# A change to a kernel

A Trainium2 kernel in raw Bass. Each change is traced through the code before it is run; then its result is given, and at the end why.

## The inputs

From the reference program:

~~~python
D_MODEL = 1024
BATCH = 1
SEQ = 1024
DEPTH = 2
GRID_W = 64
HEAD_DIM = 64
BLOCK = 128
A_HEADS = 8
A_KV = 2
B_HEADS = 8
B_KV = 2
WINDOW = 128
C_HEADS = 16
NA_ROWS = 8
NA_COLS = 16
MEM_LEN = 256
M_HEADS = 4
M_HEAD_DIM = 128
MEM_W = M_HEADS * M_HEAD_DIM
REL_BUCKETS = 32
REL_MAX_DIST = 128
ROPE_THETA = 10000.0
EPS = 1e-6
MIX_EVEN = A_HEADS * HEAD_DIM + B_HEADS * HEAD_DIM + MEM_W
MIX_ODD = C_HEADS * HEAD_DIM + MEM_W
SPLIT_EVEN = [A_HEADS * HEAD_DIM, A_KV * HEAD_DIM, A_KV * HEAD_DIM,
              B_HEADS * HEAD_DIM, B_KV * HEAD_DIM, B_KV * HEAD_DIM,
              MEM_W, MIX_EVEN]
SPLIT_ODD = [C_HEADS * HEAD_DIM, C_HEADS * HEAD_DIM, C_HEADS * HEAD_DIM,
             MEM_W, MIX_ODD]
IN_EVEN = sum(SPLIT_EVEN)
IN_ODD = sum(SPLIT_ODD)
N_EVEN = (DEPTH + 1) // 2
N_ODD = DEPTH // 2
DEPTH_2 = 1
N_MIXERS = 4
POOL_WINDOWS = (2, 4, 8, 16)
POOL_GROUP = D_MODEL // len(POOL_WINDOWS)
S5_GROUP = 16
S5_GROUPS = D_MODEL // S5_GROUP
S5_STATE = 64
def setup_inputs(seed=0):
    out = dict(first_inputs(seed))
    for name, value in second_inputs(seed + 1).items():
        if name != "x":
            out[name + "_2"] = value
    return out
def setup_inputs(seed=0):
    import zlib
    import numpy as np
    out = dict(_drawn_inputs(seed))
    spreads = {}
    factors = {'norm_gain': 5.195,
     'mem_norm_gain': 8.0,
     'q_norm_a': 8.0,
     'k_norm_a': 8.0,
     'sink_b': 8.0,
     'rel_bias': 3.097,
     'norm_mix_g_2': 4.008,
     'norm_ffn_g_2': 4.763,
     'pool_b_2': 6.988,
     'ffn_conv_b_2': 8.0}
    for name, (base, spread) in spreads.items():
        noise = np.random.default_rng([zlib.crc32(name.encode()), seed]).standard_normal(out[name].shape)
        drawn = base * np.exp(spread * noise) if base else spread * noise
        out[name] = __import__('jax').numpy.asarray(drawn.astype(out[name].dtype))
    for name, factor in factors.items():
        out[name] = (out[name] * factor).astype(out[name].dtype)
    return out
~~~

## The kernel

This version passes the check below. Parts that the changes do not touch are left out, as marked.

~~~python
import math
from contextlib import ExitStack
import numpy as np
import concourse.bass as bass
from concourse import mybir
F = mybir.dt.float32
R = mybir.dt.float32r
ALU = mybir.AluOpType
ACT = mybir.ActivationFunctionType
AX = mybir.AxisListType
S = 1024
DM = 1024
# ... lines 13 to 23 left out
B_S, B_PT, B_O, B_X = 2, 4, 6, 7
# ... lines 25 to 27 left out
        self.sem, self.n = sem, 0
    def add(self, k=1):
        self.n += k
        return self.n
# ... lines 32 to 34 left out
    def wait_ge(self, signal, value):
        if value > self.met.get(id(signal), 0):
            self.met[id(signal)] = value
            self.e.wait_ge(signal.sem, value)
class Half:
    def __init__(self, first, tiles, n, width, bank, last, rhs, kind, to):
        self.first, self.tiles, self.n, self.width, self.bank = first, tiles, n, width, bank
        self.last, self.rhs, self.kind, self.to = last, rhs, kind, to
        self.k0 = [sum(tiles[:j]) for j in range(len(tiles))]
        self.no = self.ea = self.ed = self.va = self.vd = self.vt = self.vp = 0
class Norm:
    def __init__(self, src, n, stat, base, bank, second=None):
        self.src, self.n, self.stat, self.base, self.bank, self.second = src, n, stat, base, bank, second
# ... lines 48 to 50 left out
        self.nd, self.nh, self.lo = [0] * 8, [0] * 8, [0] * 8
        self.col = self.ring = self.dst = None
        self.before = []
class Chunk:
    def __init__(self, no, layer, i, kind, j, q_slot, kv_slot, keys, wants, slots, wide, bias, sink):
        self.no, self.layer, self.i, self.kind, self.j = no, layer, i, kind, j
        self.q_slot, self.kv_slot, self.keys, self.wants = q_slot, kv_slot, keys, wants
        self.n_slots, self.cols = slots
        self.wide, self.bias, self.sink = wide, bias, sink
        self.mem = kind == "m"
        self.nh = 1 if self.mem else 2
        self.gate = [0, 0]
# ... lines 63 to 67 left out
        self.c, self.pp, self.h, self.x, self.t, self.no = c, pp, h, x, 2 * pp + x, no
        self.kt0, self.nk = c.keys(self.t)
        self.banks = [B_S, B_S + 1] if self.nk > 512 else [B_S + self.t % 2]
        self.cut = self.nk // 2 if self.nk > 512 else self.nk
        self.mx = self.rec = self.sink = self.turned = 0
        self.slot = 0
class Job:
    def __init__(self, c, pp, h, s0, s1):
        self.c, self.pp, self.h, self.scores = c, pp, h, (s0, s1)
        self.span = [range(c.keys(t)[0], c.keys(t)[0] + c.keys(t)[1] // 128) for t in (2 * pp, 2 * pp + 1)]
        both = [k for k in self.span[0] if k in self.span[1]]
        blocks = [(k, (0, 1)) for k in both]
        blocks += [(k, (0,)) for k in self.span[0] if k not in both] + [(k, (1,)) for k in self.span[1] if k not in both]
        self.banks, used = [[]], 0
        for k, who in blocks:
# ... lines 83 to 92 left out
        self.c, self.pp, self.no, self.fin, self.yc, self.pv, self.rec = c, pp, no, fin, yc, pv, rec
# ... lines 94 to 97 left out
        self.hi, self.xb, self.lo = pa + 1, pa + 2, pp + 1
# ... lines 99 to 103 left out
    def __init__(self, kind, j, base, g0, g1, first, tiles, halves=(0, 1)):
        self.halves = halves
        self.kind, self.j, self.base, self.g0, self.g1, self.first, self.tiles = kind, j, base, g0, g1, first, tiles
        self.k0 = [sum(tiles[:i]) for i in range(len(tiles))]
        self.mm = [0, 0]
def build(nc, d):
    ctx = ExitStack()
    with ctx:
# ... lines 112 to 117 left out
        YB = sb("YB", [128, 256])
        WR = sb("WR", [128, NRAW, 512])
        WS = sb("WS", [128, NSPL, 2, 256], R)
# ... lines 121 to 126 stand in the diff
        EO = sb("EO", [128, 3072])
        ID = sb("ID", [128, 128])
# ... lines 129 to 142 left out
        PS = ctx.enter_context(nc.psum_tensor("PS", [128, 8, 512], F))
# ... lines 144 to 163 left out
        def q_at(slot, part, a=0, b=S):
            o = slot * 2048 + part * 1024
            return QKV[:, o + a:o + b]
        def k_at(slot, x, part, a=0, b=S):
            o = 4096 + slot * 6144 + 2048 * x + 1024 * part
            return QKV[:, o + a:o + b]
        def v_at(slot):
            o = 4096 + slot * 6144 + 4096
            return QKV[:, o:o + 2048]
# ... lines 173 to 185 left out
        d_skew = [signal(f"d_skew{i}") for i in range(2)]
        d_y = [signal(f"d_y{i}") for i in range(2)]
        d_ys = [signal(f"d_ys{i}") for i in range(3)]
        d_edge = [signal(f"d_edge{i}") for i in range(2)]
        d_bias, d_tab, d_out, d_mkv = (signal(n) for n in ("d_bias", "d_tab", "d_out", "d_mkv"))
        s_init = signal("s_init")
        s_whi, s_wlop, s_wlov, s_wused = (signal(n) for n in ("s_whi", "s_wlop", "s_wlov", "s_wused"))
        s_mm, s_ea, s_ed, s_flip, s_rs = (signal(n) for n in ("s_mm", "s_ea", "s_ed", "s_flip", "s_rs"))
        s_score, s_mx, s_exp, s_sink, s_rec = (signal(n) for n in ("s_score", "s_mx", "s_exp", "s_sink", "s_rec"))
        s_turn, s_pth, s_ptl, s_pv = (signal(n) for n in ("s_turn", "s_pth", "s_ptl", "s_pv"))
        s_spread, s_yc, s_fin = (signal(n) for n in ("s_spread", "s_yc", "s_fin"))
        s_sq, s_acc, s_sums, s_var, s_pow, s_bcast = (signal(n) for n in ("s_sq", "s_acc", "s_sums", "s_var", "s_pow", "s_bcast"))
        s_nd, s_nh, s_nlp, s_nlv = (signal(n) for n in ("s_nd", "s_nh", "s_nlp", "s_nlv"))
        s_vec, s_vcopy = signal("s_vec"), signal("s_vcopy")
        s_cb, s_cbi = signal("s_cb"), signal("s_cbi")
        s_yh, s_ylp, s_ylv = signal("s_yh"), signal("s_ylp"), signal("s_ylv")
        s_pd, s_pp, s_pa, s_pm, s_px, s_hist = (signal(n) for n in ("s_pd", "s_pp", "s_pa", "s_pm", "s_px", "s_hist"))
        s_fm, s_fa, s_fd = (signal(n) for n in ("s_fm", "s_fa", "s_fd"))
        steps = []
# ... lines 205 to 211 stand in the diff
            for pieces, kn, n in us:
# ... lines 213 to 268 left out
        OPS = {"hl": (1, 1), "q": (2, 2), "k": (4, 4), "v": (1, 0), "rope": (1, 0), "gate": (1, 1), "x": (0, 1)}
        tasks, done, deferred, late = [], {}, [], []
# ... lines 271 to 282 stand in the diff
            if h.kind in ("v", "rope"):
# ... lines 284 to 290 stand in the diff
            if h.kind == "gate":
                h.to[0].gate[h.n] = s_ed.n
# ... lines 293 to 296 left out
            if h.kind == "rope":
# ... lines 298 to 339 stand in the diff
                        step_deferred()
                        return True
                    return False
                at["gen"], at["piece"] = tasks[at["task"]][1](), 0
            at["piece"] += 1
            if next(at["gen"], "end") == "end":
# ... lines 346 to 365 stand in the diff
            w = min(width, 512)
            nh = width // w
            def half(n):
                h = Half(first, tiles, n, w, at["bank"] % 2, n == nh - 1 or only is not None, rhs, kind, to)
                if rhs[0] == "y":
                    h.y = {c: yp[c][n] for c in range(rhs[1], rhs[1] + sum(tiles))}
                at["bank"] += 1
# ... lines 373 to 380 stand in the diff
                    if n < nh - 1:
                        yield
            if apart:
                for n in range(nh):
                    tasks.append((f"{name}:{n}", lambda n=n: half(n), len(tiles)))
            elif only is not None:
                tasks.append((name, lambda: half(only), len(tiles)))
            else:
                tasks.append((name, gen, nh * len(tiles)))
        ys_after = [None, None, None]
# ... lines 391 to 475 left out
        def finish(c, pp):
            require(f"g{c.layer}{c.i}:{pp // 2}")
            f = Fin(c, pp, s_spread.add(), s_fin.n, s_yc.n, s_pv.n, c.rec[pp])
            s_fin.add(2 if c.mem else 4)
# ... lines 480 to 492 stand in the diff
        def finish_job(job, first=0):
            for i in range(first, len(job.banks)):
# ... lines 495 to 501 left out
        def drain():
# ... lines 503 to 506 left out
            for i in range(len(job.banks)):
# ... lines 508 to 516 stand in the diff
            if pend["slots"] != slots:
# ... lines 518 to 524 left out
            for pp in range(4):
                for h in range(c.nh):
# ... lines 527 to 532 left out
                        turn_job(job, i)
# ... lines 534 to 540 stand in the diff
                        values(job, i - 2)
# ... lines 542 to 546 left out
                    if job and finish_job(job, max(nb - 2, 0)):
                        finish(job.c, job.pp)
                    recip(s1)
# ... lines 550 to 556 stand in the diff
                mx_after[c.j % 2] = s_mx.n
        def gate_held():
            name, _, pieces = tasks[at["task"]]
# ... lines 560 to 597 stand in the diff
                proj(f"o{layer}{oc}0", [out_rows(oc, q) for q in (0, 1)], "x", (oc, None), ("y", 0), only=0)
            def first_rest(oc):
                proj(f"p{layer}{oc}0", [out_rows(oc, 2)], "x", (oc, None), ("y", 8), only=0)
            def second_out(oc):
                proj(f"o{layer}{oc}1", [out_rows(oc, q) for q in (0, 1, 2)], "x", (oc, None), ("y", 0), only=1)
            def last_chunk(att, upto, end, loads):
                left, loaded, owed = 16, 0, 0.0
                for _ in att:
                    while at["task"] < upto and not gate_held():
                        pump()
                    if at["task"] >= upto:
                        next(loads, None)
                        loaded += 1
                        if loaded > 4:
                            owed += (sum(t[2] for t in tasks[at["task"]:end]) - at["piece"]) / max(left, 1)
                            while owed >= 1 and at["task"] < end:
                                pump()
                                owed -= 1
# ... lines 616 to 645 stand in the diff
            rr = []
            for n in range(2):
                s_yh.add()
# ... lines 649 to 655 stand in the diff
        def rows_out(name, norm, oc, side):
            while name not in done:
# ... lines 658 to 660 left out
        sg_after = [None, None]
        ht_after = [None, None]
        def reload(layer):
            def gen():
                ht = (s_mm, s_mm.n)
                for c in range(11):
                    yp[c] = [None, None]
                order = [(n, c) for n in (0, 1) for c in range(8)] + [(n, c) for c in range(8, 11) for n in (0, 1)]
                for k, (n, c) in enumerate(order):
                    after = ht if c < 8 else (slot_free["Q0"] if c == 8 else slot_free["KV1"])
                    i = k % 3
                    flush_late()
                    landed = d_ys[i].add(16)
# ... lines 674 to 680 stand in the diff
            return gen()
        s8, sm = 0.125, 128 ** -0.5
        def even_layer(env):
            w = d["w_in_even"]
            kinds = [("m", j) for j in range(4)] + [("a", j) for j in range(4)] + [("b", j) for j in range(4)]
            def q_task(i):
                kind, j = kinds[i]
                key, slot = f"q0{i}", i % 2
# ... lines 689 to 703 stand in the diff
            def chunk_of(i):
# ... lines 705 to 710 left out
                def keys(t):
# ... lines 712 to 718 stand in the diff
            kinds = [("m", j) for j in range(4)] + [("c", j) for j in range(8)]
            def q_task(i, only=None):
                kind, j = kinds[i]
                key, slot = f"q1{i}", i % 2
                if kind == "m":
# ... lines 724 to 733 stand in the diff
            def chunk_of(i):
                kind, j = kinds[i]
                slot = i % 2
                if kind == "m":
# ... lines 738 to 744 stand in the diff
            put("bias load", j, x, s_mx.n)
# ... lines 746 to 763 left out
        for _ in close(mem_norm):
# ... lines 765 to 771 stand in the diff
                c0 = [(128 * h, 128)]
# ... lines 773 to 781 left out
        def first_norm():
            yield
            yield
            for c in range(8):
                for n in (0, 1):
                    square(x_norm[n], c, xt[c])
                    yield
            for n in (0, 1):
# ... lines 790 to 815 stand in the diff
            before = [(s_mx, s_mx.n), (s_ed, rope_end[1]), (s_flip, rope_end[0])]
# ... lines 817 to 827 left out
        def even_tail():
# ... lines 829 to 832 left out
            for oc in range(8):
                rows_out(f"o0{oc}1", l1[1], oc, side)
# ... lines 835 to 848 stand in the diff
        def mixed(n):
# ... lines 850 to 898 left out
        def pool_task(n, g):
            u = pool_first[n, g] = add_units([w_cols(d["pool_w"][g], 0, 2, [(0, 256)])])[0]
            def later(c, px):
                yield
                yield
                square(ffn[n], c, px)
                squared[n] += 1
            def gen():
                ahead(u)
                for o in range(2):
                    c = 2 * g + o
                    bank = at["bank"] % 2
                    at["bank"] += 1
                    pool_no[n, c] = s_pm.add()
# ... lines 913 to 919 stand in the diff
        half_free, half_no, tail_val = [0] * 4, [0], {}
        def half_task(j, base, n):
            p = Ffn("in", j, base, 0, 8, *add_units(in_units(d["ffn_in"], [(base + 128 * j, 128)])), halves=(n,))
            def leave_half():
                yield
                p.freed = s_fd.add(2 if n == 0 else 4)
                put("half conv", p, n)
                if base == 0:
                    return
                yield
                yield
                p.silu = s_fa.add()
                put("half silu", p, n)
                yield
                p.product = s_fd.add()
                half_free[p.val.buf] = p.product
                put("half product", p, n)
                yield
                p.hi = s_fa.add()
                put("half hi", p, n)
                yield
                half_free[p.buf] = s_fd.add()
                ut_at.setdefault(j, [0, 0])[n] = s_fd.n
                put("half lo", p, n)
            def gen():
# ... lines 945 to 961 left out
                if base == 0:
# ... lines 963 to 969 stand in the diff
                first_rest(oc)
# ... lines 971 to 993 left out
        def odd_tail():
# ... lines 995 to 1010 left out
            while pump():
# ... lines 1012 to 1019 stand in the diff
        val, buf_free, ut_free = None, [max(half_free[0:2]), 0, max(half_free[2:4]), 0], 0
        for no, p in enumerate(plan):
# ... lines 1022 to 1054 left out
        for i, (u, _, _) in enumerate(subs):
# ... lines 1056 to 1064 left out
        def tensor_program(e):
# ... lines 1066 to 1080 left out
            for kind, *of in steps:
# ... lines 1082 to 1149 left out
                elif kind == "turn":
                    job, i = of
                    pb = (job.nos[i] - 1) % 2
                    w.wait_ge(s_exp, job.scores[1].no)
                    w.wait_ge(*until[B_PT + pb])
# ... lines 1155 to 1160 left out
                elif kind == "values":
                    job, i = of
                    c, h, no = job.c, job.h, job.nos[i]
                    pb = (no - 1) % 2
# ... lines 1165 to 1187 stand in the diff
                    nh = f.c.nh
                    w.wait_ge(s_rec, f.rec)
# ... lines 1190 to 1266 left out
        def scalar_program(e):
# ... lines 1268 to 1271 left out
            for kind, *of in steps:
# ... lines 1273 to 1367 left out
                elif kind == "square":
# ... lines 1369 to 1371 left out
                    if after is not None:
                        w.wait_ge(*after)
                    if c == 0:
                        w.wait_ge(*prev)
                        a = 1024 * j + nm.base
                        act(PY[:, a:a + nm.n], nm.src(c), ACT.Square, scale=scale).then_inc(s_sq.sem, 1)
# ... lines 1378 to 1383 left out
                elif kind == "bias make":
                    j, x, mx, _, cb, _ = of
                    w.wait_ge(s_cb, cb)
                    w.wait_ge(s_mx, mx)
# ... lines 1388 to 1394 stand in the diff
                elif kind == "last y":
                    n, yh, lo, y, after = of
                    sl = slice(512 * n, 512 * n + 512)
                    w.wait_ge(s_fin, y)
                    w.wait_ge(*after)
                    act(y_at(11, 0)[:, sl], SG[:, sl]).then_inc(s_yh.sem, 1)
# ... lines 1401 to 1448 left out
        def vector_program(e):
# ... lines 1450 to 1468 left out
            for kind, *of in steps:
# ... lines 1470 to 1571 left out
                elif kind == "recip":
# ... lines 1573 to 1575 left out
                    w.wait_ge(s_exp, s.no)
# ... lines 1577 to 1582 left out
                elif kind == "turn":
# ... lines 1584 to 1586 left out
                    w.wait_ge(s_pth, no)
                    take(PT[:, pb, 1, 0:n], PS[:, B_PT + pb, 0:n], PT[:, pb, 0, 0:n]).then_inc(s_ptl.sem, 1)
                elif kind == "finish":
# ... lines 1590 to 1608 stand in the diff
                    acc = PY[:, a:a + nm.n]
# ... lines 1610 to 1612 left out
                elif kind == "sums":
# ... lines 1614 to 1617 left out
                    e.tensor_scalar(st[:, 0:nt], PS[:, B_X, 0:nt], 1.0 / DM, EPS, ALU.mult, ALU.add).then_inc(s_var.sem, 1)
# ... lines 1619 to 1650 left out
                elif kind == "window vectors":
                    for h in range(8):
                        w.wait_ge(s_vec, h + 1)
                        if h >= 2:
                            w.wait_ge(d_skew[h % 2], 16 * (h // 2))
                        e.tensor_copy(YS[:, h % 2, :], PS[:, h % 2, :]).then_inc(s_vcopy.sem, 1)
                elif kind == "bias make":
# ... lines 1658 to 1664 left out
                    w.wait_ge(d_edge[x], edge)
# ... lines 1666 to 1672 stand in the diff
                        e.tensor_tensor(y_at(c, 1)[:, sl], YS[:, i, :], f32(y_at(c, 0)[:, sl]), ALU.subtract).then_inc(s_ylv.sem, 1)
                elif kind == "last y":
                    n, yh, _, _, _ = of
                    sl = slice(512 * n, 512 * n + 512)
                    w.wait_ge(s_yh, yh)
                    e.tensor_tensor(y_at(11, 1)[:, sl], SG[:, sl], f32(y_at(11, 0)[:, sl]), ALU.subtract).then_inc(s_ylv.sem, 1)
                elif kind == "pool columns":
                    w.wait_ge(s_exp, of[0])
                    e.tensor_tensor(PSB[:, :], COL[:, C_POOLB:C_POOLB + 8], COL[:, C_POOLS:C_POOLS + 8], ALU.mult).then_inc(s_pd.sem, 1)
                    e.tensor_tensor(GFM, COL[:, C_FING:C_FING + 8], COL[:, C_MIXG:C_MIXG + 8], ALU.mult).then_inc(s_pd.sem, 1)
# ... lines 1683 to 1769 left out
        def gpsimd_program(e):
# ... lines 1771 to 1774 left out
            for kind, *of in steps:
# ... lines 1776 to 1795 left out
                elif kind == "nsplit lo":
                    nm, c = of
                    if c % 2 == 0:
# ... lines 1799 to 1805 stand in the diff
                        w.wait_ge(d_ys[i], landed)
                        e.tensor_tensor(y_at(c, 1)[:, sl], YS[:, i, :], f32(y_at(c, 0)[:, sl]), ALU.subtract).then_inc(s_ylp.sem, 1)
                elif kind == "block lo":
                    b, = of
                    sl = slice(512 * b.n, 512 * b.n + 512)
                    w.wait_ge(s_pa, b.hi)
# ... lines 1812 to 1822 left out
        def sync_program(e):
# ... lines 1824 to 1834 left out
            for kind, *of in steps:
# ... lines 1836 to 1862 left out
                elif kind == "window vectors":
                    for h in range(8):
                        w.wait_ge(s_vcopy, h + 1)
                        e.dma_start(d["bvec"][h, :].rearrange("(p n) -> p n", p=128), YS[:, h % 2, :]).then_inc(d_skew[h % 2].sem, 16)
                elif kind == "window load":
                    c, mx, flips, ropes = of
                    for i in (0, 1):
                        w.wait_ge(d_skew[i], 64)
                    w.wait_ge(s_vec, 8)
# ... lines 1872 to 1874 left out
                    for x in (0, 1):
# ... lines 1876 to 1887 stand in the diff
                    w.wait_ge(s_mm, of[0])
                    w.wait_ge(d_mkv, 32)
                    for i, (a, b) in enumerate(((0, 2048), (4096, 6144))):
                        e.dma_start(QKV[:, 4096 + a:4096 + b].bitcast(F), d["mkv"][:, 2048 * i:2048 * i + 2048]).then_inc(d_mkv.sem, 16)
# ... lines 1892 to 1954 left out
        w_out_odd=a["w_out_odd"][0], w_mem=a["w_mem_kv"], pool_w=a["pool_w_2"][0], ffn_in=a["ffn_w_in_2"][0],
# ... lines 1956 to 1963 left out
    d["yd"] = nc.dram_tensor("yd", (12, 128, S), F, kind="Internal").ap()
# ... lines 1965 to 1969 left out
~~~

## The check

Each version is built for the chip and then run in the instruction-level simulator with its race detector on. The run must end, and the outputs must be finite and agree with the reference within bounds. A version can fail by a data race, a semaphore race, a deadlock, NaN or inf, wrong values, a read of memory that it has not written, or a refusal by the build. The simulator fills memory that was never written with NaN and refuses most reads of bytes that still belong to an earlier tile.

## Change 1, to the kernel above

~~~diff
--- before.py
+++ after.py
@@ -121,6 +121,7 @@
         QKV = sb("QKV", [128, 16384], R)
         PY = sb("PY", [128, 3584])
         YS = PY[:, 2048:3584].rearrange("p (a n) -> p a n", a=3)
+        YO = PY[:, 3072:3584]
         PT = sb("PT", [128, 2, 2, 512], R)
         F1 = sb("F1", [128, 512])
         SG = sb("SG", [128, S])
@@ -205,7 +206,7 @@
         def put(*step):
             steps.append(step)
         units, subs, half_lo, used = [], [], [], {}
-        at = {"load": 0, "split": 0, "both": 0, "bank": 0, "ys": 0, "slot": 0, "task": 0, "gen": None, "piece": 0}
+        at = {"load": 0, "split": 0, "both": 0, "bank": 0, "ys": 0, "slot": 0, "task": 0, "gen": None, "piece": 0, "rope": False, "f1": False}
         raw_at = []
         def add_units(us):
             first, tiles = len(subs), []
@@ -271,12 +272,17 @@
         ready, xt = {}, [(d_x[c], 16) for c in range(8)]
         f1, rope_end = {"after": (s_flip, 0)}, [0, 0]
         gate_busy = [False, False]
+        sg_free, yo_free = [None, None], [None]
         slot_free = {"Q0": (s_score, 0), "Q1": (s_score, 0), "KV0": (s_pv, 0), "KV1": (s_pv, 0)}
         def leave(h):
             if h.kind == "gate":
                 flush_late()
                 gate_busy[h.n] = True
             a, v = OPS[h.kind]
+            if h.kind in ("v", "rope"):
+                while at["f1"]:
+                    step_deferred()
+                at["f1"] = True
             h.ea, h.ed = s_ea.n, s_ed.n
             s_ea.add(a)
             s_ed.add(v)
@@ -284,7 +290,7 @@
                 h.f1 = f1["after"]
             h.slot_free = slot_free.get(h.to[1])
             if h.kind == "gate":
-                h.sg = (d_y[h.n], d_y[h.n].n) if h.to[0].i else sg_after[h.n]
+                h.sg = sg_free[h.n]
             put("leave", h)
             if h.kind in ("hl", "q", "k"):
                 ready[h.to[0]] = [(s_ed, s_ed.n)]
@@ -298,42 +304,59 @@
                 return rope(h)
             return None
         def flip_v(h):
-            yield
+            yield False
+            yield True
+            at["f1"] = False
             h.vt = s_flip.add()
+            h.slot_free = slot_free.get(h.to[1])
             f1["after"] = (s_flip, h.vt)
             h.va, h.vd = s_ea.add(), s_ed.add()
             put("flip v", h)
             ready[h.to[0]] = [(s_ed, s_ed.n)]
         def rope(h):
-            yield
+            yield False
+            yield True
+            while at["rope"]:
+                yield True
+            at["rope"] = True
             h.vt = s_flip.add()
             h.va, h.vd, h.vp = s_ea.n, s_ed.n, s_rs.add()
             s_ea.add(2)
             s_ed.add(2)
             put("rope 1", h)
-            yield
+            yield False
             h.vd2 = s_ed.n
             s_ed.add(6)
             f1["after"] = (s_ed, h.vd2 + 1)
             put("rope 2", h)
-            yield
+            at["f1"] = False
+            yield False
             h.vd3 = s_ed.n
             s_ed.add(2)
             put("rope 3", h)
-            yield
+            yield True
             h.vt2 = s_flip.add()
             h.va4, h.vd4 = s_ea.n, s_ed.n
             a, v = OPS[h.to[3]]
             s_ea.add(a)
             s_ed.add(v)
+            h.slot_free = slot_free[h.to[1]]
             put("rope 4", h)
+            at["rope"] = False
             rope_end[:] = [s_flip.n, s_ed.n]
             ready[h.to[0]] = [(s_ed, s_ed.n)]
-        def step_deferred():
+        def step_deferred(turns=True):
             for g in list(deferred):
-                if next(g, "end") == "end":
+                if g[1]:
+                    if not turns:
+                        continue
+                    turns = False
+                g[1] = next(g[0], "end")
+                if g[1] == "end":
                     deferred.remove(g)
-        def pump():
+        def defer(g, name=None):
+            deferred.append([g, next(g), name])
+        def pump(steps=True):
             if at["gen"] is None:
                 if at["task"] >= len(tasks):
                     if deferred:
@@ -346,20 +369,19 @@
                 done[tasks[at["task"]][0]] = True
                 at["task"] += 1
                 at["gen"], at["piece"] = None, 0
-            step_deferred()
+            if steps:
+                step_deferred()
             return True
         def require(name):
             while name not in done:
                 pump()
-            while deferred:
-                step_deferred()
         def run_dense():
             while pump():
                 pass
-        def run_upto(n):
+        def run_upto(n, wants=()):
             while at["task"] < n:
                 pump()
-            while deferred:
+            while any(g[2] in wants for g in deferred):
                 step_deferred()
         def proj(name, us, kind, to, rhs, width=S, apart=False, only=None):
             first, tiles = add_units(us)
@@ -373,8 +395,7 @@
                 yield from products(h)
                 g = leave(h)
                 if g is not None:
-                    next(g, None)
-                    deferred.append(g)
+                    defer(g, h.to[0])
             def gen():
                 for n in range(nh):
                     yield from half(n)
@@ -480,13 +501,15 @@
             s_yc.add(0 if c.mem else 2)
             spread_at[pp % 2] = f.no
             c.fins.append(f)
+            f.stored = yo_free[0]
             put("finish", f)
             if pp % 2 == 1:
                 n = pp // 2
                 gate_busy[n] = False
+                sg_free[n] = (s_fin, f.y)
                 if c.i != 11:
-                    d_y[n].add(16)
-                    late.append((c, n, d_y[n].n))
+                    yo_free[0] = (d_y[n], d_y[n].add(16))
+                    late.append((c, n))
         def flush_late():
             while late:
                 put("store", *late.pop(0))
@@ -508,9 +531,9 @@
                 if i >= 2:
                     values(job, i - 2)
                 turn_job(job, i)
-            yield
+            yield False
             if finish_job(job, max(len(job.banks) - 2, 0)):
-                yield
+                yield True
                 finish(job.c, job.pp)
         def stream(c):
             slots = (c.n_slots, c.cols)
@@ -534,7 +557,7 @@
                     exps(s0)
                     if not c.wide:
                         exps(s1)
-                    yield
+                    yield False
                     while bias_make:
                         put("bias make", *bias_make.pop(0))
                     for i in range(2, nb):
@@ -550,7 +573,7 @@
                     pend["job"] = Job(c, pp, h, s0, s1)
                     if pp == 3 and c.kind == "c" and c.j < 7:
                         bias_load(c.j + 1, h)
-                    yield
+                    yield True
                     flush_late()
             slot_free[f"Q{c.q_slot}"] = (s_score, s_score.n)
             if c.kind == "b":
@@ -560,38 +583,25 @@
             return name[-2:] in (":0", ":1") and gate_busy[int(name[-1])] and at["piece"] >= pieces - 1
         def interleave(att, upto, left):
             owed = 0.0
-            for _ in att:
-                if at["task"] < upto or deferred:
-                    todo = sum(t[2] for t in tasks[at["task"]:upto]) - (at["piece"] if at["task"] < upto else 0)
+            for turns in att:
+                if at["task"] < upto:
+                    todo = sum(t[2] for t in tasks[at["task"]:upto]) - at["piece"]
                     owed += max(todo, 1) / max(left, 1)
-                    while owed >= 1:
-                        if at["task"] < upto and gate_held():
-                            break
-                        if at["task"] < upto:
-                            pump()
-                        else:
-                            step_deferred()
+                    while owed >= 1 and at["task"] < upto and not gate_held():
+                        pump(False)
                         owed -= 1
+                step_deferred(turns)
                 left -= 1
         def in_units(w, cols):
             return [w_cols(w, 0, 4, cols), w_cols(w, 4, 4, cols)]
         def pairs_of(base, j):
             return [(base + 64 * j, 64), (base + 64 * (4 + j), 64)]
         yp = {}
-        def chunk_loop(layer, q_task, rows, w_in, gate0, w_out, chunk_of, steps_of, env):
+        def chunk_loop(layer, q_task, beside, rows, w_in, gate0, w_out, chunk_of, steps_of, env):
             last_rows = [rows(i) for i in range(12)]
             mine = [chunk_of(i) for i in range(12)]
-            def gate_task(i):
-                proj(f"g{layer}{i}", in_units(w_in, [(gate0 + c, m) for c, m in rows(i)]), "gate", (mine[i], None), ("h", layer), apart=True)
-            if layer == 0:
-                q_task(0)
-                gate_task(0)
-            else:
-                for n in (0, 1):
-                    q_task(0, n)
-                    proj(f"g{layer}0:{n}", in_units(w_in, [(gate0 + c, m) for c, m in rows(0)]), "gate", (mine[0], None), ("h", layer), only=n)
-            first_tasks = len(tasks) - 1
-            yield
+            def gate_task(i, n):
+                proj(f"g{layer}{i}:{n}", in_units(w_in, [(gate0 + c, m) for c, m in rows(i)]), "gate", (mine[i], None), ("h", layer), only=n)
             def out_rows(oc, q):
                 return w_rows(w_out, [last_rows[4 * q + k] for k in range(4)], 128 * oc)
             def first_out(oc):
@@ -616,30 +626,39 @@
                     left -= 1
                 for _ in loads:
                     pass
+            if layer == 0:
+                q_task(0)
+                gate_task(0, 0)
+            else:
+                q_task(0, 0)
+                gate_task(0, 0)
+                q_task(0, 1)
+            marks = [len(tasks)]
+            for i in range(11):
+                beside(i, gate_task)
+                marks.append(len(tasks))
+            gate_task(11, 1)
+            marks.append(len(tasks))
+            for oc in range(8):
+                first_out(oc)
+            end = len(tasks)
+            env["last"](first_rest, second_out)
+            yield
             pend["slots"] = None
             before = env["before"]
             if before:
                 while next(before, "end") != "end":
                     pump()
-            run_upto(first_tasks)
+            run_upto(marks[0], mine[0].wants)
             for i in range(12):
                 c = mine[i]
                 start_chunk(c)
                 att = stream(c)
-                if i < 11:
-                    q_task(i + 1)
-                    gate_task(i + 1)
-                    upto = len(tasks) - 1
-                else:
-                    upto = len(tasks)
-                    for oc in range(8):
-                        first_out(oc)
-                    end = len(tasks)
-                    env["last"](first_rest, second_out)
-                    last_chunk(att, upto, end, reload(layer))
+                if i == 11:
+                    last_chunk(att, marks[12], end, reload(layer))
                     break
-                interleave(att, upto, steps_of(i))
-                run_upto(upto)
+                interleave(att, marks[i + 1], steps_of(i))
+                run_upto(marks[i + 1], mine[i + 1].wants)
             for _ in drain():
                 if at["task"] < end:
                     pump()
@@ -649,7 +668,7 @@
                 put("last y", n, s_yh.n, s_ylv.add(), mine[11].fins[2 * n + 1].y, slot_free["KV1"])
                 rr.append((s_ylv, s_ylv.n))
             yp[11] = rr
-            sg_after[0] = sg_after[1] = (s_ylv, s_ylv.n)
+            sg_after[0] = sg_after[1] = sg_free[0] = sg_free[1] = (s_ylv, s_ylv.n)
             run_upto(end)
             ht_after[0] = (s_mm, s_mm.n)
             env["tail"]()
@@ -674,7 +693,7 @@
                     s_yh.add()
                     on = s_ylv if k % 2 else s_ylp
                     yp[c][n] = (on, on.add())
-                    put("y back", k, n, c, i, landed, s_yh.n, yp[c][n], after, ys_after[i], (d_y[n], 16 * (11 * layer + c + 1)))
+                    put("y back", k, n, c, i, landed, s_yh.n, yp[c][n], after, ys_after[i], (d_y[n], 16 * (11 * layer + c + 1)), yo_free[0])
                     ys_after[i] = yp[c][n]
                     if k % 2 == 1:
                         yield
@@ -689,15 +708,34 @@
                 if kind == "m":
                     proj(key, in_units(w, [(1536 + 128 * j, 128)]), "hl", (key, f"Q{slot}", slot, sm), ("h", 0))
                 elif kind == "a":
-                    if j == 0:
-                        proj("ka", in_units(w, [(512, 128)]), "rope", ("ka", "KV1", 1, "k", 1), ("h", 0))
-                        proj("va", in_units(w, [(640, 128)]), "v", ("va", "KV1", 1), ("h", 0))
                     proj(key, in_units(w, pairs_of(0, j)), "rope", (key, f"Q{slot}", slot, "q", 0), ("h", 0))
                 else:
-                    if j == 0:
-                        proj("kb", in_units(w, [(1280, 128)]), "k", ("kb", "KV0", 0), ("h", 0))
-                        proj("vb", in_units(w, [(1408, 128)]), "v", ("vb", "KV0", 0), ("h", 0))
                     proj(key, in_units(w, pairs_of(768, j)), "q", (key, f"Q{slot}", slot), ("h", 0))
+            def k_half(n):
+                proj(f"ka:k{n}", in_units(w, [(512, 128)]), "rope", ("ka", "KV1", 1, "k", 1), ("h", 0), only=n)
+            def q_half(n):
+                proj(f"q04:q{n}", in_units(w, pairs_of(0, 0)), "rope", ("q04", "Q0", 0, "q", 0), ("h", 0), only=n)
+            def beside(i, gate_task):
+                if i == 1:
+                    k_half(0)
+                elif i == 2:
+                    proj("va", in_units(w, [(640, 128)]), "v", ("va", "KV1", 1), ("h", 0))
+                if i == 3:
+                    gate_task(3, 1)
+                    q_half(1)
+                    gate_task(4, 0)
+                    return
+                q_task(i + 1)
+                if i == 1:
+                    k_half(1)
+                elif i == 5:
+                    proj("kb", in_units(w, [(1280, 128)]), "k", ("kb", "KV0", 0), ("h", 0))
+                gate_task(i, 1)
+                if i == 2:
+                    q_half(0)
+                elif i == 6:
+                    proj("vb", in_units(w, [(1408, 128)]), "v", ("vb", "KV0", 0), ("h", 0))
+                gate_task(i + 1, 0)
             def rows(i):
                 kind, j = kinds[i]
                 return {"m": [(1024 + 128 * j, 128)], "a": pairs_of(0, j), "b": pairs_of(512, j)}[kind]
@@ -712,7 +750,7 @@
                     lo, hi = max(t - 1, 0), min(t + 2, 8)
                     return lo, 128 * (hi - lo)
                 return Chunk(i, 0, i, kind, j, slot, 0, keys, (f"q0{i}", "kb", "vb"), (4, 384), False, "b", [j, j + 4])
-            return chunk_loop(0, q_task, rows, w, 2048, d["w_out_even"], chunk_of, lambda i: 8 if i < 4 else 16, env)
+            return chunk_loop(0, q_task, beside, rows, w, 2048, d["w_out_even"], chunk_of, lambda i: 8 if i < 4 else 16, env)
         c_keys = {0: (0, 4), 1: (0, 4), 2: (0, 5), 3: (1, 5), 4: (2, 5), 5: (3, 5), 6: (4, 4), 7: (4, 4)}
         def odd_layer(env):
             w = d["w_in_odd"]
@@ -724,10 +762,19 @@
                     proj(key if only is None else f"{key}:{only}", in_units(w, [(3072 + 128 * j, 128)]), "hl",
                          (key, f"Q{slot}", slot, sm), ("h", 1), only=only)
                 else:
+                    proj(key, in_units(w, [(128 * j, 128)]), "q", (key, f"Q{slot}", slot), ("h", 1))
+            def beside(i, gate_task):
+                kind, j = kinds[i + 1]
+                if kind == "c":
                     kv = (j + 1) % 2
+                    proj(f"vc{j}", in_units(w, [(2048 + 128 * j, 128)]), "v", (f"vc{j}", f"KV{kv}", kv), ("h", 1))
                     proj(f"kc{j}", in_units(w, [(1024 + 128 * j, 128)]), "k", (f"kc{j}", f"KV{kv}", kv), ("h", 1))
-                    proj(f"vc{j}", in_units(w, [(2048 + 128 * j, 128)]), "v", (f"vc{j}", f"KV{kv}", kv), ("h", 1))
-                    proj(key, in_units(w, [(128 * j, 128)]), "q", (key, f"Q{slot}", slot), ("h", 1))
+                    gate_task(i, 1)
+                    q_task(i + 1)
+                else:
+                    q_task(i + 1)
+                    gate_task(i, 1)
+                gate_task(i + 1, 0)
             def rows(i):
                 kind, j = kinds[i]
                 return [(1024 + 128 * j, 128)] if kind == "m" else [(128 * j, 128)]
@@ -738,7 +785,7 @@
                     return Chunk(12 + i, 1, i, kind, j, slot, 0, lambda t: (0, 256), (f"q1{i}", "mkv1", "mkv1"), (4, 256), False, None, None)
                 return Chunk(12 + i, 1, i, kind, j, slot, (j + 1) % 2, lambda t: (c_keys[t][0], 128 * c_keys[t][1]),
                              (f"q1{i}", f"kc{j}", f"vc{j}"), (3, 640), True, "c", None)
-            return chunk_loop(1, q_task, rows, w, 3584, d["w_out_odd"], chunk_of, lambda i: 8 if i < 4 else 16, env)
+            return chunk_loop(1, q_task, beside, rows, w, 3584, d["w_out_odd"], chunk_of, lambda i: 8 if i < 4 else 16, env)
         cb_ready = {}
         def bias_load(j, x):
             d_edge[x].add(32)
@@ -765,7 +812,6 @@
             pass
         for _ in norm_split(mem_norm, C_MEMG, mem_at, MRING, [], [(d_mem, 16)] * 8):
             pass
-        put("hot load")
         for layer in (0, 1):
             w = d["w_mem"][layer]
             for h in range(4):
@@ -790,26 +836,8 @@
                 yield from close(x_norm[n])
                 yield
                 yield from norm_split(x_norm[n], C_G0, ht_half(n), HRING, [(s_nd, 8)] if n == 0 else x_norm[0].lo[4:], xt)
-        at["both"] = len(subs)
         env0, env1 = {"before": None}, {}
         even, odd = even_layer(env0), odd_layer(env1)
-        next(even)
-        mem_tasks = len(tasks) - 3
-        for _ in first_norm():
-            if at["task"] < mem_tasks:
-                pump()
-        run_upto(mem_tasks)
-        mem_end = (ready["mk1"][0], ready["mv1"][0], s_mm.n)
-        slot_free["Q0"] = slot_free["Q1"] = (s_mm, s_mm.n)
-        slot_free["KV1"] = (d_mkv, 32)
-        d_mkv.add(32)
-        put("mem keep", mem_end)
-        put("tables")
-        put("window vectors")
-        s_vec.add(8)
-        s_vcopy.add(8)
-        for i in (0, 1):
-            d_skew[i].add(64)
         def l1_first():
             yield from close(l1[0])
             yield
@@ -835,14 +863,6 @@
             ht_after[1] = (s_mm, s_mm.n)
             for _ in side:
                 pass
-        env0.update(last=even_last, tail=even_tail)
-        for _ in even:
-            pass
-        for k in slot_free:
-            slot_free[k] = (s_mm, s_mm.n)
-        put("mem back", s_mm.n)
-        d_mkv.add(32)
-        ready["mkv1"] = [(d_mkv, d_mkv.n)]
         blocks, pool_first, plan = {}, {}, []
         pool_no, squared = {}, [0, 0]
         state = {"side": iter(()), "first": False}
@@ -913,7 +933,7 @@
                     if o == 1:
                         used[u] = used[u + 1] = (s_pm, s_pm.n)
                     put("pool mm", n, g, o, u, bank, s_px.add())
-                    deferred.append(later(c, (s_px, s_px.n)))
+                    defer(later(c, (s_px, s_px.n)))
                     if o == 0:
                         yield
             tasks.append((f"pool{n}{g}", gen, 2))
@@ -963,7 +983,7 @@
                     tail_val[n] = p
                 else:
                     p.val = tail_val[n]
-                deferred.append(leave_half())
+                defer(leave_half())
             tasks.append((f"half{j}{base}{n}", gen, 4))
         def odd_last(first_rest, second_out):
             for oc in range(8):
@@ -1012,8 +1032,35 @@
                 next(other, None)
             for _ in other:
                 pass
+        ut_at = {}
+        at["both"] = len(subs)
+        mem_tasks = len(tasks)
+        env0.update(last=even_last, tail=even_tail)
         env1.update(before=l1_second(), last=odd_last, tail=odd_tail)
-        ut_at = {}
+        next(even)
+        for _ in first_norm():
+            if at["task"] < mem_tasks:
+                pump()
+        run_upto(mem_tasks, ("mv0", "mv1"))
+        mem_end = (ready["mk1"][0], ready["mv1"][0], s_mm.n)
+        slot_free["Q0"] = slot_free["Q1"] = (s_mm, s_mm.n)
+        slot_free["KV1"] = (d_mkv, 32)
+        d_mkv.add(32)
+        put("hot load")
+        put("mem keep", mem_end)
+        put("tables")
+        put("window vectors")
+        s_vec.add(8)
+        s_vcopy.add(8)
+        for i in (0, 1):
+            d_skew[i].add(64)
+        for _ in even:
+            pass
+        for k in slot_free:
+            slot_free[k] = (s_mm, s_mm.n)
+        put("mem back", s_mm.n)
+        d_mkv.add(32)
+        ready["mkv1"] = [(d_mkv, d_mkv.n)]
         for _ in odd:
             pass
         odd_end = state["mm"]
@@ -1165,23 +1212,25 @@
                     first, final = i == 0, i == len(job.banks) - 1
                     for sig, value in ready[c.wants[2]]:
                         w.wait_ge(sig, value)
-                    w.wait_ge(s_ptl, no)
+                    w.wait_ge(s_pth, no)
                     if first:
                         w.wait_ge(*until[B_O])
-                    for z, (k, who, o) in enumerate(job.banks[i]):
-                        n = 128 * len(who)
-                        out = PS[:, B_O, 256 * h + 128 * who[0]:256 * h + 128 * who[0] + n]
-                        hi, lo = PT[:, pb, 0, o:o + n], PT[:, pb, 1, o:o + n]
-                        a, b = first and z == 0, final and z == len(job.banks[i]) - 1
-                        if c.mem:
-                            vv = v_at(c.kv_slot)[:, 512 * c.j + 256 * k:512 * c.j + 256 * k + 256]
-                            e.matmul(out, vv[:, 0:128], hi, start=a, stop=False)
-                            e.matmul(out, vv[:, 0:128], lo, start=False, stop=False)
-                            m = e.matmul(out, vv[:, 128:256], hi, start=False, stop=b)
-                        else:
-                            vv = v_at(c.kv_slot)[:, 256 * k + 128 * h:256 * k + 128 * h + 128]
-                            e.matmul(out, vv, hi, start=a, stop=False)
-                            m = e.matmul(out, vv, lo, start=False, stop=b)
+                    for part in (0, 1):
+                        if part == 1:
+                            w.wait_ge(s_ptl, no)
+                        for z, (k, who, o) in enumerate(job.banks[i]):
+                            n = 128 * len(who)
+                            out = PS[:, B_O, 256 * h + 128 * who[0]:256 * h + 128 * who[0] + n]
+                            p = PT[:, pb, part, o:o + n]
+                            a, b = first and z == 0 and part == 0, final and z == len(job.banks[i]) - 1 and part == 1
+                            if c.mem:
+                                vv = v_at(c.kv_slot)[:, 512 * c.j + 256 * k:512 * c.j + 256 * k + 256]
+                                m = e.matmul(out, vv[:, 0:128], p, start=a, stop=b)
+                                if part == 0:
+                                    e.matmul(out, vv[:, 128:256], p, start=False, stop=False)
+                            else:
+                                vv = v_at(c.kv_slot)[:, 256 * k + 128 * h:256 * k + 128 * h + 128]
+                                m = e.matmul(out, vv, p, start=a, stop=b)
                     m.then_inc(s_pv.sem, 1)
                 elif kind == "finish":
                     f, = of
@@ -1388,7 +1437,7 @@
                     act(INNER[x][0:64, 0:512], EDGE[x][0:64, 128:640]).then_inc(s_cbi.sem, 1)
                     act(INNER[x][64:128, 64:576], EDGE[x][64:128, 192:704]).then_inc(s_cbi.sem, 1)
                 elif kind == "y back":
-                    k, n, c, i, landed, yh, lo, after, _, _ = of
+                    k, n, c, i, landed, yh, lo, after, _, _, _ = of
                     w.wait_ge(d_ys[i], landed)
                     w.wait_ge(*after)
                     act(y_at(c, 0)[:, 512 * n:512 * n + 512], YS[:, i, :]).then_inc(s_yh.sem, 1)
@@ -1590,19 +1639,22 @@
                     f, = of
                     c = f.c
                     sg = SG[:, 256 * f.pp:256 * f.pp + 256]
+                    y = sg if c.i == 11 else YO[:, 256 * (f.pp % 2):256 * (f.pp % 2) + 256]
+                    if f.stored is not None and f.pp % 2 == 0 and c.i != 11:
+                        w.wait_ge(*f.stored)
                     w.wait_ge(s_spread, f.no)
                     w.wait_ge(s_ed, c.gate[f.pp // 2])
                     e.scalar_tensor_tensor(out=sg, in0=PS[:, B_X, 0:256], scalar=0.5, in1=sg, op0=ALU.mult, op1=ALU.mult).then_inc(s_fin.sem, 1)
                     if c.mem:
                         w.wait_ge(s_pv, f.pv)
                         w.wait_ge(s_fin, f.fin + 1)
-                        e.tensor_tensor(sg, PS[:, B_O, 0:256], sg, ALU.mult).then_inc(s_fin.sem, 1)
+                        e.tensor_tensor(y, PS[:, B_O, 0:256], sg, ALU.mult).then_inc(s_fin.sem, 1)
                         continue
                     w.wait_ge(s_yc, f.yc + 2)
                     for x in (0, 1):
                         e.tensor_tensor(YB[HALF[x], :], YB[HALF[x], :], PS[HALF[x], B_O, 256 * x:256 * x + 256], ALU.add).then_inc(s_fin.sem, 1)
                     w.wait_ge(s_fin, f.fin + 3)
-                    e.tensor_tensor(sg, YB[:, :], sg, ALU.mult).then_inc(s_fin.sem, 1)
+                    e.tensor_tensor(y, YB[:, :], sg, ALU.mult).then_inc(s_fin.sem, 1)
                 elif kind == "acc":
                     nm, j, i, squared, prev = of
                     a = 1024 * j + nm.base
@@ -1666,7 +1718,7 @@
                     e3 = EDGE[x].rearrange("p (r c) -> p r c", c=64)
                     e.tensor_tensor(e3, e3, CM[:, :].unsqueeze(1).to_broadcast([128, 14, 64]), ALU.add).then_inc(s_cb.sem, 1)
                 elif kind == "y back":
-                    k, n, c, i, _, yh, lo, _, _, _ = of
+                    k, n, c, i, _, yh, lo, _, _, _, _ = of
                     if lo[0] is s_ylv:
                         sl = slice(512 * n, 512 * n + 512)
                         w.wait_ge(s_yh, yh)
@@ -1799,7 +1851,7 @@
                         w.wait_ge(s_nh, nm.nh[c])
                         e.tensor_tensor(nm.dst(1, c), nm.ring[c % 4][:, 0:nm.n], f32(nm.dst(0, c)), ALU.subtract).then_inc(s_nlp.sem, 1)
                 elif kind == "y back":
-                    k, n, c, i, landed, yh, lo, _, _, _ = of
+                    k, n, c, i, landed, yh, lo, _, _, _, _ = of
                     if lo[0] is s_ylp:
                         sl = slice(512 * n, 512 * n + 512)
                         w.wait_ge(s_yh, yh)
@@ -1876,12 +1928,13 @@
                         src = bass.AP(d["bvec"].tensor, (c.j + 4 * x) * 65536 + 127, [[511, 128], [1, 384]])
                         e.dma_start(bias_at(c.j)[:, x, :], src).then_inc(d_bias.sem, 16)
                 elif kind == "store":
-                    c, n, _ = of
+                    c, n = of
                     w.wait_ge(s_fin, c.fins[2 * n + 1].y)
-                    e.dma_start(d["yd"][c.i, :, 512 * n:512 * n + 512], SG[:, 512 * n:512 * n + 512]).then_inc(d_y[n].sem, 16)
+                    e.dma_start(d["yd"][c.i, :, 512 * n:512 * n + 512], YO).then_inc(d_y[n].sem, 16)
                 elif kind == "y back":
-                    k, n, c, i, _, _, _, _, after, stored = of
+                    k, n, c, i, _, _, _, _, after, stored, kept = of
                     w.wait_ge(*stored)
+                    w.wait_ge(*kept)
                     w.wait_ge(*after)
                     e.dma_start(YS[:, i, :], d["yd"][c, :, 512 * n:512 * n + 512]).then_inc(d_ys[i].sem, 16)
                 elif kind == "mem back":
~~~

### Trace

1. Hunks in order.
- YO = PY[:, 3072:3584], new.
- `at` gains "rope" and "f1"; `sg_free` and `yo_free` are new. `leave` waits for "f1", and the gate wait becomes `sg_free`.
- `flip_v` and `rope` yield True/False and re-read `slot_free`. `step_deferred` gains turns; `defer` is new; `pump`, `require` and `run_upto` drain less.
- `half` in `proj` uses `defer`. `finish` records `stored`, `sg_free`, `yo_free`.
- `interleave` and `chunk_loop`: all tasks are queued up front, with `marks` and `beside`.
- "y back" gains a `kept` wait.
- K, V, Q and gate tasks are reordered in both layers. "hot load" moves. `pool_task` and `half_task` use `defer`.
- "values" runs its hi part before its lo part. "finish" writes YO; "store" reads YO.

2. YO against YS. YS is PY[2048:3584] in three 512-column slots, so YO is byte for byte YS[:, 2, :]. "window vectors" uses `h % 2`, slots 0 and 1 only. "y back" with i = 2 loads by DMA into that slot. Does it overtake a store? Sync now has `w.wait_ge(*kept)`, with kept the latest `yo_free[0]`. The reload begins only once `at["task"] >= upto`, and gate 11:1 is held until chunk 10's pp 3 finish clears `gate_busy[1]`. The latest store is therefore the last one. Closed.

3. YO reuse in a chunk. For pp 0 and 1, columns 0:256 and 256:512 are written; the store waits `s_fin`. The pp 2 finish carries `f.stored = yo_free[0]`, the n = 0 store, and waits it because `f.pp % 2 == 0`. Is that store issued in an earlier step? `finish(pp=1)` runs in a later iteration, whose end has `flush_late()`; the pp 2 finish comes at least one iteration later. The wait points backwards, so no cycle forms. Chunk 11 writes SG and is not stored.

4. SG reuse. Gate n of the next chunk waits `sg_free[n] = (s_fin, f.y)`. The last finish op reads sg and writes YO, and f.y stands for the end of that finish in the store's own wait. At the layer change `sg_free` gets the `s_ylv` value of "last y", which waited `s_yh`, covering the Scalar read too.

5. Gate order. Layer 0, i = 0: marks[0] covers q00 and g00:0; then q01, g00:1, g01:0. `finish` for pp 2 requires g00:1, which precedes g01:0. Middle trip i = 3: g03:1, q_half(1), g04:0. Last: g011:1, then marks[12]. `gate_held` tests the last two characters, and "ka:k0" does not match ":0". Consistent.

6. q04 half 0 is queued beside chunk 2, whose Q slot is also Q0. Does rope 4 overwrite live queries? Seven halves of work are ahead: va 2, q03 2, g02:1 one, q04 one, g03:0 one. It is sixth of seven, near step 7 of 8. Rope 4 needs several further deferred steps, and `h.slot_free` is re-read just before `put("rope 4", h)`. Chunk 2's end then has set `slot_free["Q0"]`. No fault is shown, though lines of `stream` are left out.

7. "values". Part 0 has z = 0 with start = a; every other matmul has start False. For mem, part 0 issues v_hi·hi and v_lo·hi, and part 1 issues v_hi·lo with stop = b: the same three products as before. `s_pth` gates the hi reads and `s_ptl` gates the lo reads. One start clears the bits of the bank and quadrants, as the Trainium skill's page "PSUM — Partial Sum Buffer" describes; later columns overwrite and then add. This closes.

8. `defer`, by Python's rules: `deferred.append([g, next(g), name])`. `next(g)` has no default, so every generator passed must yield at least once. `rope` and `flip_v` start with `yield False`. The pool's `later` starts with `yield`. These three survive.

9. The remaining caller is `defer(leave_half())`. Its body starts `p.freed = s_fd.add(...)`, `put("half conv", p, n)`, `if base == 0: return`, and only then `yield`. For base == 0, is there any yield before the return? The printed lines are contiguous and show none. The old code appended the generator unadvanced, and `step_deferred` used `next(g, "end")`, which tolerated an immediate end. With the new form, `next(g)` raises StopIteration.

10. Is `defer` reached with base == 0? The tail of `gen` is `if base == 0: ... tail_val[n] = p`, `else: p.val = tail_val[n]`, then `defer(leave_half())` at the indentation of `if` and `else`, so both arms reach it. The else arm needs `tail_val[n]`, which only the base == 0 arm fills, so base 0 tasks have to exist and run first. `gen` is itself a generator, run by `next(at["gen"], "end")`. Python turns a StopIteration escaping from inside a generator body into RuntimeError "generator raised StopIteration", so the default "end" in `pump` does not absorb it. Nothing printed catches it. The first base 0 half task stops kernel construction before any program for an engine is complete.

11. "hot load" after the memory tasks: its body and its consumers' waits are left out, so nothing is claimed.

12. Weighing. The YO/YS alias, the gates, the ropes and the split "values" all close on printed lines or show no fault. The base == 0 `leave_half` fails on every schedule while the kernel is being built, before a simulated race or value could matter. The forecast is that construction of the kernel aborts with a Python exception, counted as a refusal by the build.

Verdict before the run: the build refuses it (chance of passing: 6 in 100).

### Result

The version passed the check. It also gave the right result on a Trainium2 chip.

## Why change 1 passed

A near version read memory that it had not written, or went out of bounds:

~~~text
RuntimeError: Attempt to read data for sbuf tensor QKV (id: 11) accessed memory that's partially uninitialized
~~~

From that version to this one:

~~~diff
--- before.py
+++ after.py
@@ -650,5 +650,5 @@
                 while next(before, "end") != "end":
                     pump()
-            run_upto(marks[0])
+            run_upto(marks[0], mine[0].wants)
             for i in range(12):
                 c = mine[i]
@@ -1042,5 +1042,5 @@
             if at["task"] < mem_tasks:
                 pump()
-        run_upto(mem_tasks)
+        run_upto(mem_tasks, ("mv0", "mv1"))
         mem_end = (ready["mk1"][0], ready["mv1"][0], s_mm.n)
         slot_free["Q0"] = slot_free["Q1"] = (s_mm, s_mm.n)
~~~

Change 1 stops draining every deferred step at `run_upto`; only `while any(g[2] in wants for g in deferred)` still drains. A value half is complete only when `flip_v` reaches `put("flip v", h)`. `defer` stops it at `yield False`, the next `step_deferred` only carries it to `yield True`, and another is needed to emit the flip.

The "f1" loop in `leave` forces out the previous flip, but no later value or rotary half leaves before "mem keep" to force out the last memory one. `run_upto(mem_tasks, ("mv0", "mv1"))` does, because `defer(g, h.to[0])` names it. Only then is `ready["mv1"][0]` taken into `mem_end` and "mem keep" put. `run_upto(marks[0], mine[0].wants)` guards chunk 0 in the same way.

At these two calls the near version uses the empty default `wants=()`. Its last value flip can still be pending, and an `mv1` entry left by an earlier head can supply a stale wait. A reader of QKV then runs before those columns are written, as "partially uninitialized" says. The message names QKV but no instruction; the reader is likely "mem keep". The deciding rule comes from the code: a consumer is emitted only after its named producers are flushed.

The trace in hindsight. Step 9 went wrong. It quoted the body of `leave_half` as starting with `p.freed = s_fd.add(...)`, but the printed kernel has `def leave_half():` followed by `yield`, then `p.freed`. So `next(g)` in `defer` returns at that first yield, no StopIteration arises, and the base 0 `return` is met later by `next(g[0], "end")`. Steps 10 and 12 built a certain abort on the misquotation. The passing version has no such fault.

Step 8 tested only whether generators yield at once. No step asked what the removed `while deferred` drains had guaranteed, or whether the last `flip_v` is emitted before "mem keep"; the printed `wants` arguments answer that.

Step 6's wording is loose, but its list is right: the seven halves are all those queued beside chunk 2. Five of them stand before the first q04 half (two of `va`, two of `q03`, one gate), which makes it the sixth of seven as stated.

To carry over. When a change replaces a full drain of deferred emission steps with one by name, check at each consumer that the last producer's name is in the drained set; before claiming that an eagerly advanced generator ends at once, reread its first printed line.
